# A change to a kernel

A Trainium2 kernel in Tile. Each change is traced through the code before it is run; then its result is given, and at the end why.

## The inputs

From the reference program:

~~~python
D_MODEL = 1024
BATCH = 1
SEQ = 512
DEPTH = 2
HEAD_DIM = 64
BLOCK = 128
ROPE_THETA = 10000.0
EPS = 1e-6
A_HEADS = 8
IDX_HEADS = 4
IDX_DIM = 64
TOPK_MAX = 256
B_Q_HEADS = 8
B_KV_HEADS = 2
WINDOW = 128
C_HEADS = 8
A_WIDTH = A_HEADS * HEAD_DIM
B_WIDTH = B_Q_HEADS * HEAD_DIM
B_KV_WIDTH = B_KV_HEADS * HEAD_DIM
C_WIDTH = C_HEADS * HEAD_DIM
SPLIT_SIZES = (
    A_WIDTH, A_WIDTH, A_WIDTH, A_WIDTH,
    IDX_HEADS * IDX_DIM, IDX_DIM, IDX_HEADS,
    B_WIDTH, B_KV_WIDTH, B_KV_WIDTH, B_WIDTH,
    C_WIDTH, C_WIDTH, C_WIDTH, C_WIDTH,
    D_MODEL, D_MODEL, D_MODEL,
)
D_IN = int(sum(SPLIT_SIZES))
SPLIT_OFFSETS = [int(o) for o in np.cumsum(SPLIT_SIZES)[:-1]]
kernel_name = "hybrid_dsa_swa_stickbreak_gated_trunk"
_drawn_inputs = setup_inputs
def setup_inputs(seed: int = 0) -> dict:
    key = jax.random.key(seed)
    ks = jax.random.split(key, 13)
    f32 = jnp.float32
    def nrm(k, shape, scale):
        return jax.random.normal(k, shape, dtype=f32) * scale
    return {
        "x": nrm(ks[0], (BATCH, SEQ, D_MODEL), 1.0),
        "c": nrm(ks[1], (BATCH, D_MODEL), 1.0),
        "norm_g": 1.0 + nrm(ks[2], (DEPTH, D_MODEL), 0.02),
        "w_ada": nrm(ks[3], (DEPTH, D_MODEL, 3 * D_MODEL), 0.2 * D_MODEL ** -0.5),
        "b_ada": nrm(ks[4], (DEPTH, 3 * D_MODEL), 0.02),
        "w_in": nrm(ks[5], (DEPTH, D_MODEL, D_IN), D_MODEL ** -0.5),
        "sinks": nrm(ks[6], (DEPTH, B_Q_HEADS), 0.5),
        "w_br_a": nrm(ks[7], (DEPTH, A_WIDTH, D_MODEL), A_WIDTH ** -0.5),
        "w_br_b": nrm(ks[8], (DEPTH, B_WIDTH, D_MODEL), B_WIDTH ** -0.5),
        "w_br_c": nrm(ks[9], (DEPTH, C_WIDTH, D_MODEL), C_WIDTH ** -0.5),
        "w_out": nrm(ks[10], (DEPTH, D_MODEL, D_MODEL), D_MODEL ** -0.5),
        "final_g": 1.0 + nrm(ks[11], (D_MODEL,), 0.02),
    }
def setup_inputs(seed=0):
    import zlib
    import numpy as np
    out = dict(_drawn_inputs(seed))
    spreads = {}
    factors = {'norm_g': 8.0,
     'b_ada': 7.485,
     'sinks': 8.0,
     'w_br_a': 4.045,
     'w_br_b': 4.171,
     'final_g': 2.827}
    for name, (base, spread) in spreads.items():
        noise = np.random.default_rng([zlib.crc32(name.encode()), seed]).standard_normal(out[name].shape)
        drawn = base * np.exp(spread * noise) if base else spread * noise
        out[name] = __import__('jax').numpy.asarray(drawn.astype(out[name].dtype))
    for name, factor in factors.items():
        out[name] = (out[name] * factor).astype(out[name].dtype)
    return out
~~~

## The kernel

This version passes the check below. Parts that the changes do not touch are left out, as marked.

~~~python
import heapq
from contextlib import ExitStack
import numpy as np
import concourse.bass as bass
import concourse.tile as tile
from concourse import mybir
from concourse._compat import with_exitstack
import concourse._compat as _compat
def _quiet(msg, *args, **kwargs):
    pass
_compat.warn_once_per_call_stack = _quiet
_compat.log.warn_once_per_call_stack = _quiet
# ... lines 13 to 21 left out
OP = mybir.AluOpType
D = 1024
S = 512
P = 128
# ... lines 26 to 33 left out
SPACE = {"c0": 865, "c1": 7720, "c2": 1802, "a0": 1361, "a1": 13022, "a2": 500, "b0": 2448, "b1": 10119, "b2": 1676, "ag": 12129, "as": 6930, "t": 2422}
# ... lines 35 to 38 left out
NAMES = ("aq", "ak", "av", "ag", "iq", "ik", "iw", "bq", "bk", "bv", "bg", "cq", "ck", "cv", "cg", "ma", "mb", "mc")
OFFS = dict(zip(NAMES, np.cumsum((0,) + SIZES)[:-1].tolist()))
def _cols(name, lo, n):
    return list(range(OFFS[name] + lo, OFFS[name] + lo + n))
FIRST = (
# ... lines 44 to 52 left out
TILES = (
    [("cg2", _cols("cg", 256, 128)), ("cg3", _cols("cg", 384, 128)), ("bk", _cols("bk", 0, 128))]
# ... lines 55 to 57 left out
TIDX = {n: i for i, (n, _) in enumerate(TILES)}
# ... lines 59 to 62 left out
class Weave:
    def __init__(self):
        self.items = []
        self.now = 0.0
        self.events = set()
    def run(self, streams):
        live = [[g, 0.0, None] for g in streams]
        while live:
            done = False
            for st in live:
                if st[1] > self.now:
                    continue
                if st[2] is not None:
                    if not (st[2]() if callable(st[2]) else st[2] in self.events):
                        continue
# ... lines 78 to 87 left out
                elif kind == "need":
                    st[2] = item[1]
                elif kind == "set":
                    self.events.add(item[1])
                else:
                    self.items.append(item[2:])
# ... lines 94 to 100 left out
def by_tile(wv, *gens):
# ... lines 102 to 104 left out
    while live:
        s = next((s for s in live if ready(s)), None)
        if s is None:
            yield need(lambda: any(ready(s) for s in live))
            continue
# ... lines 110 to 112 left out
        except StopIteration:
            live.remove(s)
            continue
        if isinstance(item, list):
            for it in item:
                yield it
        elif item[0] == "need":
# ... lines 120 to 124 left out
class View:
    def __init__(self, tile_, ops, at, dtype):
        self.tile, self.ops, self.at, self.dtype = tile_, ops, at, dtype
# ... lines 128 to 133 left out
    def rearrange(self, how, a):
        assert how == "p (a b) -> p a b"
        n, w = self.at.shape
        at = np.lib.stride_tricks.as_strided(self.at, (n, a, w // a), (self.at.strides[0], self.at.strides[1] * (w // a), self.at.strides[1]))
# ... lines 138 to 140 left out
    def to_broadcast(self, shape):
        return self._with(np.broadcast_to(self.at, shape), self.dtype, "to_broadcast", shape)
    @property
    def shape(self):
        return self.at.shape
    def real(self):
        ap = self.tile.real()
        for name, arg, *more in self.ops:
            ap = ap.rearrange(arg, a=more[0]) if more else getattr(ap, name)(arg)
        return ap
    def region(self):
        whole = self.tile.at
        p0, f0 = divmod(self.at.__array_interface__["data"][0] - whole.__array_interface__["data"][0], whole.shape[1])
        free = list(zip(self.at.strides[1:], self.at.shape[1:]))
        lo = f0 + sum(min(0, s * (n - 1)) for s, n in free)
        hi = f0 + sum(max(0, s * (n - 1)) for s, n in free) + 1
        return p0, p0 + self.at.shape[0], lo, hi
class Place:
    def __init__(self, pool, shape, dtype, ap=None):
        self.pool, self.shape, self.dtype, self.ap = pool, tuple(shape), dtype, ap
        n = 1
        for d in shape[1:]:
            n *= d
        self.at = np.empty((shape[0], n), np.uint8)
# ... lines 165 to 168 left out
    def real(self):
        if self.ap is None:
            self.ap = self.pool.make(self.shape, self.dtype, self.slot)
        return self.ap
    def view(self):
        return View(self, (), self.at.reshape(self.shape), self.dtype)
class Places:
    def __init__(self, name, pool, n):
        self.name, self.pool, self.fixed = name, pool, not n
        self.tiles = []
    def make(self, shape, dtype, slot):
        return self.pool.tile(list(shape), dtype, name=self.name, tag=f"{self.name}_{slot}", bufs=1)
class Instr:
    __slots__ = ("i", "alts", "writes", "reads", "preds", "succs", "left", "est", "tiles", "start", "end", "prio", "bound", "engine", "taken", "hold")
class Way:
    __slots__ = ("op", "args", "kw", "cost", "lag", "mode", "port")
class Recorder:
    PIPE = 0.17
    CROSS = 0.055
    ROUNDS = 5
    def __init__(self, tc, nc, psum, sbuf):
        self.tc, self.nc, self.psum, self.sbuf = tc, nc, psum, sbuf
        self.classes = {}
        self.list = []
        self.real = {"PE": nc.tensor, "ACT": nc.scalar, "DVE": nc.vector, "POOL": nc.gpsimd, "SP": nc.sync}
    def fixed(self, ap):
        return Place(Places("fixed", None, 0), ap.shape, ap.dtype, ap).view()
    def tile(self, tag, shape, dtype=F32):
        if tag not in self.classes:
            self.classes[tag] = Places(tag, self.psum if tag[:3] == "ps_" else self.sbuf, SLOTS.get(tag, 1))
        c = self.classes[tag]
        c.tiles.append(Place(c, shape, dtype))
        return c.tiles[-1].view()
    def engine(self, name):
        rec = self
        class Engine:
            def __getattr__(self, op):
                return lambda *a, **kw: rec.add({name: (op, a, kw)})
        return Engine()
    def add(self, ways):
# ... lines 209 to 215 stand in the diff
        for views, w in ((x.reads, False), (x.writes, True)):
            for v in views:
                t, r = v.tile, v.region()
                if op == "matmul" and w and kw["start"]:
                    r = (r[0], r[1], 0, S)
                keep = []
                for (j, r2, w2) in t.seen:
                    over = r[0] < r2[1] and r2[0] < r[1] and r[2] < r2[3] and r2[2] < r[3]
                    if over and j is not x and (w or w2):
                        x.preds[j.i] = j
                    if not (w and over and r[0] <= r2[0] and r2[1] <= r[1] and r[2] <= r2[2] and r2[3] <= r[3] and j is not x):
                        keep.append((j, r2, w2))
                t.seen = keep + [(x, r, w)]
        x.tiles = list({id(v.tile): v.tile for v in x.reads + x.writes if not v.tile.pool.fixed}.values())
        for j in x.preds.values():
            j.succs.append(x)
        x.alts = {}
        for e, (op, args, kw) in ways.items():
            x.alts[e] = self.price(x, e, op, args, kw)
        x.prio = x.i
        self.list.append(x)
    def price(self, x, engine, op, args, kw):
        y = Way()
        y.op, y.args, y.kw, y.mode, y.port = op, args, kw, None, False
        o = x.writes[0] if x.writes else None
        if op == "preload_act_table_set":
            y.cost = y.lag = 1.3
            return y
        if op == "dma_start":
            n = 1
            for d in (o or x.reads[0]).shape:
                n *= d
            y.cost, y.lag, y.mode = 0.35 if engine == "SP" else 0.1, n * 4 / 365e3, "dma"
            return y
        n = 1
        for d in o.shape[1:]:
# ... lines 252 to 258 stand in the diff
                c, y.mode = 4 * n / 2.4e3 / 2 + 0.03, "c"
                y.cost, y.lag = c, 2 * c + self.PIPE
            else:
                rhs, y.mode = args[2], "m"
                c = 4 * n / 2.4e3 + 0.01 if rhs.dtype == F32 else 0.06 if rhs.dtype == BF16 else 0.4375e-3 * n + 0.007
                y.cost, y.lag = c, c + self.PIPE
            return y
        accum = "accum_out" in kw
        if engine == "ACT":
            b = 0.1 if isinstance(kw.get("bias"), View) or isinstance(kw.get("scale"), View) else 0.0
            c = 0.2 + 0.82e-3 * n + (b if not accum else 0.08) - (0.03 if from_psum else 0)
        elif engine == "DVE":
            y.port = not from_psum and op not in ("max", "match_replace", "memset", "reciprocal")
            if op == "tensor_tensor_scan":
                c = 1.21
            elif op == "max":
                c = 0.15 + 1.05e-3 * args[1].shape[-1]
            elif op == "match_replace":
                c = 0.145 + 1.05e-3 * args[2].shape[-1]
            elif n <= 16:
                c = 0.2 + (0.1 if accum else 0)
            elif op == "tensor_tensor_reduce":
                c = 0.147 + 1.05e-3 * n
            elif from_psum:
                c = 0.147 + 1.05e-3 * n + (0.08 if accum else 0)
            elif op in ("tensor_scalar", "tensor_copy"):
                c = 0.2 + 0.45e-3 * n if op == "tensor_scalar" else 0.15 + 0.5e-3 * n
            elif op == "memset":
# ... lines 287 to 289 left out
        else:
# ... lines 291 to 293 left out
            elif op == "tensor_copy":
                c = 0.2 + 0.82e-3 * n
            elif op == "tensor_scalar":
# ... lines 297 to 299 left out
        y.cost = y.lag = c
        return y
    def forward(self):
        E = {e: {"free": 0.0, "mode": None, "ready": {}, "pend": []} for e in self.real}
        port = dma_free = 0.0
        waiting = {}
        for x in self.list:
            x.left, x.est, x.bound, x.taken = len(x.preds), 0.0, len(x.tiles), False
            for t in x.tiles:
                waiting.setdefault(id(t), []).append(x)
# ... lines 310 to 318 left out
        def give(c):
            while c.given < len(c.tiles) and c.free:
                t = c.tiles[c.given]
                c.given += 1
                if not t.users:
                    continue
# ... lines 325 to 330 left out
        for x in self.list:
# ... lines 332 to 336 left out
        while len(out) < len(self.list):
            best = None
            for name, e in E.items():
                free, pend, ready = e["free"], e["pend"], e["ready"]
                while pend and pend[0][0] <= free + 1e-9:
                    i = heapq.heappop(pend)[1]
                    ready[i] = self.list[i]
                mine = None
                for i in list(ready):
                    x = ready[i]
                    if x.taken:
                        del ready[i]
                        continue
                    y = x.alts[name]
                    at = max(free, port) if y.port else free
                    if len(x.alts) > 1 and self.elsewhere(x, name, at, E, port):
                        continue
# ... lines 354 to 356 left out
                if mine is None or mine[0] > free + 1e-9:
                    while pend and self.list[pend[0][1]].taken:
                        heapq.heappop(pend)
                    if pend:
                        est, i = pend[0]
                        x = self.list[i]
                        at = max(est, port) if x.alts[name].port else est
                        key = (at, x.prio, i)
                        if (mine is None or key < mine) and not (len(x.alts) > 1 and self.elsewhere(x, name, at, E, port)):
                            mine = key
                        elif mine is None:
                            mine = None
                if mine is not None:
                    asked = max(free, self.list[mine[2]].est)
                    if best is None or (mine[0], asked, mine) < best[:3]:
                        best = (mine[0], asked, mine, name)
            assert best is not None, "no instruction may go"
            (at, _, i), name = best[2:]
            e, x = E[name], self.list[i]
            y = x.alts[name]
            x.taken, x.engine = True, name
            e["ready"].pop(i, None)
# ... lines 379 to 385 stand in the diff
            if y.port:
                port = at + hold
            if y.mode == "dma":
                x.end = dma_free = max(at + 1.9, dma_free) + y.lag
            else:
                x.end = at + y.lag + (hold - y.cost)
            out.append(x)
            for s in x.succs:
                s.est = max(s.est, x.end + self.between(x, s))
                s.left -= 1
                offer(s)
            for t in x.tiles:
                t.users -= 1
                t.done = max(t.done, x.end + self.CROSS)
                if t.users == 0:
# ... lines 401 to 403 left out
    def between(self, x, s):
        if x.engine == "PE" and "PE" in s.alts:
            return x.start - x.end
        return 0.0 if list(s.alts) == [x.engine] and x.alts[x.engine].mode != "dma" else self.CROSS
    def elsewhere(self, x, name, at, E, port):
        end = at + x.alts[name].cost
        for o, y in x.alts.items():
            if o != name:
                t = max(E[o]["free"], at, port if y.port else 0.0) + y.cost
# ... lines 413 to 415 left out
    def latest(self, end, out):
        late = {x.i: end - x.hold for x in out}
        after, first = {}, {}
        for x in out:
            for t in x.tiles:
                first.setdefault(id(t), x)
        nxt = {}
        for x in out:
            for t in x.tiles:
                if first[id(t)] is x and t.before is not None:
                    nxt[id(t.before)] = x
        for x in reversed(out):
# ... lines 428 to 431 left out
            if x.engine in after:
                v = min(v, late[after[x.engine]] - x.hold)
# ... lines 434 to 437 left out
            after[x.engine] = x.i
        return late
    def order(self):
        best = None
        for n in range(self.ROUNDS):
            end, out = self.forward()
            if best is None or end < best[0]:
                best = (end, [(x, x.engine) for x in out], [(t, t.slot) for c in self.classes.values() for t in c.tiles])
            late = self.latest(end, out)
            for x in self.list:
                x.prio = late[x.i]
        for t, slot in best[2]:
            t.slot = slot
        return best[1]
    def emit(self, order):
        def real(v):
            return v.real() if isinstance(v, View) else v
# ... lines 455 to 460 stand in the diff
    return ("op", cost, fn, [c + (phase[0],) for c in chunks])
def wait(ns):
    return ("wait", ns)
def need(e):
    return ("need", e)
def put(e):
    return ("set", e)
@with_exitstack
def trunk(ctx, tc, xT, vecs, w_ss, w_gt, w_first, w_t, w_v, w_br, w_o, rope, consts, out):
    nc = tc.nc
    const = ctx.enter_context(tc.tile_pool(name="const", bufs=1))
    sb = ctx.enter_context(tc.tile_pool(name="sb", bufs=1))
    ps = ctx.enter_context(tc.tile_pool(name="ps", bufs=1, space=bass.MemoryType.PSUM))
    dram = ctx.enter_context(tc.tile_pool(name="dram", bufs=1, space=bass.MemoryType.DRAM))
    rec = Recorder(tc, nc, ps, sb)
    PE, ACT, DVE, POOL, SP = (rec.engine(e) for e in ("PE", "ACT", "DVE", "POOL", "SP"))
    def fixed(name, shape, dt=F32):
        return rec.fixed(const.tile(shape, dt, name=name))
    def zbank():
        return rec.tile("ps_z", [P, S])
    def sbank():
        return rec.tile("ps_s", [P, S])
    def ybank():
        return rec.tile("ps_s", [P, S])
    def t512(tag, bufs=None, dt=F32):
# ... lines 486 to 491 stand in the diff
    def cast(out, x, scale=None):
        if scale is None:
            ways = {"ACT": ("copy", (out, x), {}), "DVE": ("tensor_copy", (), dict(out=out, in_=x))}
            if not in_psum(x):
                ways["POOL"] = ("tensor_copy", (), dict(out=out, in_=x))
        else:
            ways = {"ACT": ("activation", (out, x, AF.Copy), dict(scale=scale)), "DVE": ("tensor_scalar", (out, x, scale, None), dict(op0=OP.mult))}
        rec.add(ways)
    def both(out, a, b, op_):
        how = ("tensor_tensor", (), dict(out=out, in0=a, in1=b, op=op_))
        rec.add({"DVE": how} if in_psum(a, b) else {"POOL": how, "DVE": how})
    def fill(out, v):
        rec.add({"POOL": ("memset", (out, v), {}), "DVE": ("memset", (out, v), {})})
    def sq_(out, x):
        how = ("tensor_tensor", (), dict(out=out, in0=x, in1=x, op=OP.mult))
        rec.add({"ACT": ("activation", (out, x, AF.Square), {}), "DVE": how, "POOL": how})
    ACT.preload_act_table_set("natural_log_exp_and_others")
    small = fixed("small", [P, 16 + 40 * L + P], F32)
# ... lines 510 to 516 left out
    nones = fixed("nones", [P, P], F32R)
    DVE.memset(f(nones), -1.0)
    epst = fixed("epst", [P, 1], F32)
    DVE.memset(epst, EPS)
    cs = fixed("cs", [P, 8], F32)
    csr = fixed("csr", [P, D], F32)
    sk8 = fixed("sk8", [P, 8 * L], F32)
    class Chunks:
# ... lines 525 to 530 left out
        def load(self, upto):
            while self.nload < min(upto + 1, len(self.seq)):
# ... lines 533 to 536 left out
                n = src.shape[1]
                t = rec.tile("wstage", [P, S], F32)
# ... lines 539 to 541 left out
        def do_split(self, upto):
            while self.nsplit < min(upto + 1, len(self.seq)):
# ... lines 544 to 546 left out
                if not self.seq[i][1]:
                    t, n = self.raw.pop(i)
                    h = rec.tile("whi", [P, S], F32R)
                    lo = rec.tile("wlo", [P, S], F32R)
                    cast(h[:, :n], t[:, :n])
                    both(lo[:, :n], t[:, :n], f(h[:, :n]), OP.subtract)
                    self.split[i] = (h, lo)
                    self.used.add(i)
                self.nsplit += 1
        def ahead(self, i, first):
            self.load(i + self.LD)
            self.do_split(min(i + self.LS, first + 3))
            self.load(i + self.LD)
        def get(self, i):
            if self.seq[i][1]:
                self.used.add(i)
                return self.raw.pop(i)[0]
            return self.split.pop(i)
    st = {}
    mods = [fixed(f"mods{l}", [P, 24], F32) for l in range(L)]
    amul = [fixed(f"amul{l}", [P, 8], F32) for l in range(L)]
    def dot(l, m, q, w, o):
        DVE.scalar_tensor_tensor(w, w, 1.0, csr[:, S * (q % 2):S * (q % 2) + S], op0=OP.mult, op1=OP.mult, accum_out=o[:, q:q + 1])
        if q % 2:
            DVE.tensor_scalar(mods[l][:, m:m + 1], o[:, q - 1:q], o[:, q:q + 1], b_ada[l][:, m:m + 1], op0=OP.add, op1=OP.add)
    def ada_step(l, j, q, w):
# ... lines 573 to 575 left out
        if q == 3:
            DVE.scalar_tensor_tensor(amul[l][:, j:j + 1], mods[l][:, 8 + j:9 + j], 1.0, g_sb[l][:, j:j + 1], op0=OP.add, op1=OP.mult)
    def ada_ss(l, j, q):
        return op(0, lambda w: ada_step(l, j, q, w), (w_ss[l, j, q], True))
    def ada_load(j):
        st["wada", j] = [rec.tile("Y", [P, 2 * S], F32) for _ in range(2)]
        for i in range(2):
            SP.dma_start(st["wada", j][i].rearrange("p (a b) -> p a b", a=2), w_ss[0, j, 2 * i:2 * i + 2].rearrange("q p s -> p q s"))
    def ada_first(j):
        o = rec.tile("dot", [P, 4], F32)
        for i in range(2):
            w, m = st["wada", j][i], 8 * i + j
            DVE.scalar_tensor_tensor(w, w, 1.0, csr, op0=OP.mult, op1=OP.mult, accum_out=o[:, i:i + 1])
            DVE.tensor_tensor(out=mods[0][:, m:m + 1], in0=o[:, i:i + 1], in1=b_ada[0][:, m:m + 1], op=OP.add)
        DVE.scalar_tensor_tensor(amul[0][:, j:j + 1], mods[0][:, 8 + j:9 + j], 1.0, g_sb[0][:, j:j + 1], op0=OP.add, op1=OP.mult)
# ... lines 591 to 596 left out
    FULL, HALVES = slice(0, S), (slice(0, S // 2), slice(S // 2, S))
    def square(k, xk, cs_):
# ... lines 599 to 601 left out
        else:
# ... lines 603 to 606 left out
            else:
                both(st["sq"][:, cs_], st["sq"][:, cs_], t, OP.add)
    def rstd(cs_):
# ... lines 610 to 612 left out
        mm(p, f(nones), st["sq"][:, cs_], True, False)
        mm(p, f(nones), st["sq7"], False)
# ... lines 615 to 620 left out
    def make_u(l, k, xk, cs_=FULL):
# ... lines 622 to 626 left out
        for o in (st["uh"][k][:, cs_], t):
            rec.add({"ACT": ("activation", (o, xk[:, cs_], AF.Identity), dict(scale=sc, bias=sh)),
                     "DVE": ("tensor_scalar", (o, xk[:, cs_], sc, sh), dict(op0=OP.mult, op1=OP.add))})
        both(st["ul"][k][:, cs_], t, f(st["uh"][k][:, cs_]), OP.subtract)
    def sigmoid_from(z, s=None):
# ... lines 632 to 634 left out
        rec.add({"DVE": how, "POOL": how})
# ... lines 636 to 643 left out
        st[name] = g
    def m_evac(z, name):
        st[name] = sigmoid_from(z, t512("sm", 2))
    def rope_evac(z):
        zs, m2, zc = t512("zs"), t512("m2"), t512("zc")
        cast(zs, z)
# ... lines 650 to 652 left out
        both(m2, m2, sin_t, OP.mult)
        both(zc, zc, m2, OP.add)
        return zc
    H0, H1 = slice(0, 64), slice(64, 128)
    def key_and_value(z):
        zs, m2, zc = t512("zs"), t512("m2"), t512("zc")
        cast(zs, z)
        cast(zc[H0], z[H0])
        SP.dma_start(zc[H1], zs[H0])
        for a, b in ((0, 32), (32, 0), (64, 32), (96, 0)):
            SP.dma_start(m2[a:a + 32], zs[b:b + 32])
        both(zc, zc, cos_t, OP.mult)
        both(m2, m2, sin_t, OP.mult)
        both(zc, zc, m2, OP.add)
        tb = sbank()
        for t in range(4):
            PE.transpose(tb[:, 128 * t:128 * t + 128], zs[:, 128 * t:128 * t + 128], ident)
        v = st["vb"] = rec.tile("vb", [P, 4, P], F32)
        cast(v[:, :, 64:128], tb.rearrange("p (a b) -> p a b", a=4)[:, :, 64:128])
        return zc
    def stack_q(r, scale=None, sbuf=True):
        q = rec.tile("Q", [P, 2, S], F32R)
        for e, (a, b) in enumerate(((H0, H1), (H1, H0))):
            if scale is None:
                cast(q[a, e], r[a])
                both(q[b, e], r[a], f(q[a, e]), OP.subtract)
            else:
                cast(q[a, e], r[a], scale)
                DVE.scalar_tensor_tensor(q[b, e], r[a], scale, f(q[a, e]), op0=OP.mult, op1=OP.subtract)
# ... lines 682 to 691 stand in the diff
        st["nk"] += 1
# ... lines 693 to 699 stand in the diff
        if kind in ("ag", "bg", "cg"):
            gate_evac(z, name)
        elif kind in ("ma", "mb", "mc"):
            m_evac(z, name)
        elif kind == "cq":
            st[name] = stack_q(z, 0.125, sbuf=False)
        elif kind == "ck":
            st[name] = stack_k(z, sbuf=False)
        elif kind in ("aq", "bq", "iq"):
            st[name] = stack_q(rope_evac(z))
        elif kind == "ak":
            st[name] = stack_k(rope_evac(z))
        elif name == "ik":
            r = key_and_value(z)
            kh, kl = st["ki"] = new_kh(), rec.tile("KI", [P, S], F32R)
            cast(kh[:, 0], r)
            both(kl, r, f(kh[:, 0]), OP.subtract)
        elif name == "bk":
            r = rope_evac(z)
            kh, kl = st["kb"] = new_kh(), new_kh()
            for kv, (a, b) in enumerate(((H0, H1), (H1, H0))):
                cast(kh[a, kv], r[a])
                cast(kh[b, kv], f(kh[a, kv]))
                both(kl[a, kv], r[a], f(kh[a, kv]), OP.subtract)
                both(kl[b, kv], r[a], f(kh[a, kv]), OP.subtract)
    def ttile(l, name):
        def half(h):
            def fn(w):
# ... lines 728 to 731 left out
                for i in range(4):
                    k = 4 * h + i
                    wh, wl = hi[:, 128 * i:128 * i + 128], lo[:, 128 * i:128 * i + 128]
                    mm(z, wh, st["uh"][k], k == 0, False)
                    mm(z, wh, st["ul"][k], False, False)
                    mm(z, wl, st["uh"][k], False, k == 7)
# ... lines 738 to 741 left out
    def first_phase(l):
        def prep():
            s4 = [sbank() for _ in range(4)]
            st["first"] = [zbank(), zbank(), sbank(), sbank(), sbank(), sbank(), zbank()]
        yield op(0, prep)
        def mms(k, w, cs_):
            fb = st["first"]
            for i in range(NF):
# ... lines 750 to 752 left out
                mm(z, hi[:, c], uh, k == 0 and cs_.start == 0, False)
                mm(z, hi[:, c], ul, False, False)
                mm(z, lo[:, c], uh, False, k == 7)
# ... lines 756 to 787 left out
    def v_phase(l):
        def prep():
            st["vc"] = rec.tile("vc", [P, 4, S], F32)
            st["va"] = rec.tile("va", [P, 4, S], F32)
# ... lines 792 to 794 left out
        for g in range(3):
            n, o = VGRP[g], VOFF[g]
            for k in range(KT):
                def fn(w, g=g, k=k, n=n, o=o):
# ... lines 799 to 801 left out
                    for t in range(4):
                        z = st["vps"][t]
                        ts = slice(128 * t, 128 * t + 128)
                        mm(z[:, :n], st["uh"][k][:, ts], hi[:, :n], k == 0, False)
                        mm(z[:, :n], st["uh"][k][:, ts], lo[:, :n], False, False)
                        mm(z[:, :n], st["ul"][k][:, ts], hi[:, :n], False, k == 7)
                        if k == 7:
                            for name, a, b, sc in dests:
                                a0, b0 = max(a, o), min(b, o + n)
                                if a0 < b0:
# ... lines 812 to 815 left out
                                    else:
                                        cast(dst, src)
                yield op(1930, fn, (w_v[l, g, k][:, :n], False))
    def indexer():
        def dots(i, h):
            W = 128 * (i + 1)
            def fn():
# ... lines 823 to 825 left out
                kh, kl = st["ki"]
                ts = slice(128 * i, 128 * i + 128)
                mm(p[:, :W], q[:, e, ts], kh[:, 0, :W], True)
                mm(p[:, :W], q[:, e, ts], kl[:, :W], False)
                r = t512("e", 2)
                rec.add({"ACT": ("activation", (r[:, :W], p[:, :W], AF.Relu), {}), "DVE": ("tensor_scalar", (r[:, :W], p[:, :W], 0.0, None), dict(op0=OP.max))})
                if h == 0:
                    st["score", i] = rec.tile(f"score{i}", [P, W], F32)
                s = st["score", i]
                acc = tri0[:, 384 - 128 * i:512] if h == 0 else s
                DVE.scalar_tensor_tensor(s, r[:, :W], st["iw"][:, i, h:h + 1], acc, op0=OP.mult, op1=OP.add)
            return op(2 * W / 2.4, fn)
# ... lines 838 to 844 left out
    def hold_topk(y):
        POOL.tensor_copy(out=m8_tile()[:, 0:1], in_=f(y[:, 0:1]))
    def topk():
        yield need("idx")
        for i in (1, 2, 3):
            for n in range(TOPK // 8):
                def fn(i=i):
                    s = st["score", i]
                    m8 = m8_tile()
                    DVE.max(m8, s)
                    DVE.match_replace(s, m8, s, LOW)
                yield op(0, fn)
                yield wait(SPACE["t"])
            def fin(i=i):
                s = st["score", i]
                DVE.tensor_scalar(s, s, -2.0e38, NEG, op0=OP.is_gt, op1=OP.mult)
            yield op(0, fin)
        yield put("topk")
    def finish_pair(b, p, y):
        t = t512("e", 2)
        DVE.tensor_tensor(out=t, in0=y, in1=st.pop(f"{b}g{p}"), op=OP.mult)
        y2 = rec.tile("Y", [P, 2 * S], F32R)
        yh, yl = y2[:, :S], y2[:, S:]
        cast(yh, t)
        both(yl, t, f(yh), OP.subtract)
# ... lines 870 to 875 stand in the diff
            kh, kl = st[f"ck{p}"]
            zb, pt = [None] * 5, [None] * 5
            for i in (3, 2, 0, 1):
                ts, W = slice(128 * i, 128 * i + 128), 128 * i + 128
                o, first = [None] * 2, [False] * 2
                for e in range(2):
                    bk, c0 = apos(e, i)
                    if zb[bk] is None:
                        zb[bk], first[e] = sbank(), True
                    o[e] = zb[bk][:, c0:c0 + W]
# ... lines 886 to 894 stand in the diff
                u32 = mybir.dt.uint32
                rec.add({"ACT": ("activation", (t, z, AF.Abs), {}),
                         "DVE": ("tensor_scalar", (t.bitcast(u32), z.bitcast(u32), 0x7FFFFFFF, None), dict(op0=OP.bitwise_and))})
                ACT.activation(t, t, AF.Exp, scale=-1.0)
                ACT.activation(t, t, AF.Ln, bias=1.0)
                DVE.scalar_tensor_tensor(t, z, 0.0, t, op0=OP.min, op1=OP.subtract)
                fill(t[:, 511:512], BIG)
                back = t[:, 0:511][:, ::-1]
                DVE.tensor_tensor_scan(back, z[:, 1:512][:, ::-1], back, BIG, op0=OP.add, op1=OP.subtract)
                ACT.activation(t, t, AF.Exp, scale=-1.0)
            st["p", p] = pt
        return op(2700, fn)
    def mixer_c():
        for p in range(4):
            yield need(f"ck{p}")
            yield wait(SPACE["c0"])
# ... lines 911 to 920 left out
    def apos(e, i):
# ... lines 922 to 926 left out
    def keys(b, i):
        return (0, 128 * (i + 1)) if b != "b" else (max(0, 128 * (i - 1)), 256 if i else 128)
    def softmax_qk(b, p):
        def fn():
            q = st[f"{b}q{p}"]
            pos = apos if b == "a" else bpos
            nb = 5 if b == "a" else 4
            banks = [None] * nb
            pt = [None] * nb
            mx = rec.tile("mx", [P, 8], F32)
            nm = rec.tile("nm", [P, 8], F32)
            den = rec.tile("den", [P, 8], F32)
            es = (0, 1)
            for i in (3, 2, 0, 1) if b == "a" else (2, 3, 1, 0):
                ts = slice(128 * i, 128 * i + 128)
                k0, W = keys(b, i)
                o, first = [None] * 2, [False] * 2
                for e in es:
                    bk, c0 = pos(e, i)
                    if banks[bk] is None:
                        banks[bk], pt[bk], first[e] = sbank(), t512("t", 10), True
# ... lines 948 to 964 stand in the diff
                h = 2 * p + e
                es = slice(4 * e, 4 * e + 4)
                if b == "a":
                    DVE.tensor_scalar(nm[:, es], mx[:, es], -0.125, None, op0=OP.mult)
                else:
                    DVE.tensor_scalar(nm[:, es], mx[:, es], sk8[:, 8 * st["l"] + h:8 * st["l"] + h + 1], -0.125, op0=OP.max, op1=OP.mult)
                for i in (3, 2, 1, 0):
                    bk, c0 = pos(e, i)
                    t = pt[bk][:, c0:c0 + keys(b, i)[1]]
                    ACT.activation(t, t, AF.Exp, bias=nm[:, 4 * e + i:4 * e + i + 1], scale=0.125,
                                   accum_out=den[:, 4 * e + i:4 * e + i + 1])
                if b == "b":
                    ACT.activation(mx[:, es], nm[:, es], AF.Exp, bias=sink[:, 8 * st["l"] + h:8 * st["l"] + h + 1])
                    DVE.tensor_tensor(out=den[:, es], in0=den[:, es], in1=mx[:, es], op=OP.add)
                DVE.reciprocal(den[:, es], den[:, es])
                for i in (3, 2, 1, 0):
                    bk, c0 = pos(e, i)
                    t = pt[bk][:, c0:c0 + keys(b, i)[1]]
                    r = den[:, 4 * e + i:4 * e + i + 1]
                    rec.add({"DVE": ("tensor_scalar", (t, t, r, None), dict(op0=OP.mult)), "ACT": ("activation", (t, t, AF.Copy), dict(scale=r))})
            st["p", p] = pt
        return op(1900 if b == "a" else 1400, fn)
    def softmax_tr(b, p):
        def fn():
            pt = st.pop(("p", p))
            pos, tpos = (bpos, btpos) if b == "b" else (apos, cpos)
# ... lines 991 to 995 left out
            for e in range(2):
                for j in range(4):
                    bk, c0 = tpos(e, j)
                    if tb[bk] is None:
                        tb[bk] = sbank()
                    for i in (range(j, min(4, j + 2)) if b == "b" else range(j, 4)):
                        sbk, s0 = pos(e, i)
                        kc = s0 + 128 * j - keys(b, i)[0]
                        PE.transpose(tb[bk][:, c0 + 128 * (i - j):c0 + 128 * (i - j) + 128], pt[sbk][:, kc:kc + 128], ident)
                    left[bk] -= 1
                    if not left[bk]:
                        W = 384 if b == "b" and bk >= 2 else 512
                        PT[bk] = t512("t", 10)
                        cast(PT[bk][:, :W], tb[bk][:, :W])
            st["pt", p] = PT
        return op(1520 if b == "b" else 2180, fn)
    def softmax_pv(b, p):
        def fn():
# ... lines 1014 to 1016 left out
            for j in range(4):
                W = min(256, S - 128 * j) if b == "b" else S - 128 * j
                for e in range(2):
                    bk, c0 = tpos(e, j)
                    h = 2 * p + e
                    c = 64 * (h // 4 if b == "b" else h)
                    mm(y[64 * e:64 * e + 64, 128 * j:128 * j + W], st["v" + b][:, j, c:c + 64], PT[bk][:, c0:c0 + W], j == 0)
# ... lines 1024 to 1046 left out
    def prep_stream(l):
        for b in "cba":
            for p in range(4):
                if (b, p) == ("b", 0):
                    yield need(BKEY)
                    yield ttile(l, "bk")
                if b == "c" and p < 2:
                    yield need("idx")
                elif p >= 2:
                    yield need(f"{b}free{p - 2}")
                elif b == "b":
                    yield need(f"cfree{p + 2}")
                elif b == "a":
# ... lines 1060 to 1072 left out
    def branch_item(l, b, d):
        def fn(w):
            z = zbank()
            hi, lo = w
            for k in range(4):
                yh, yl = st[f"y{b}", k]
                wh, wl = hi[:, 128 * k:128 * k + 128], lo[:, 128 * k:128 * k + 128]
                mm(z, wh, yh, k == 0, False)
                mm(z, wh, yl, False, False)
                mm(z, wl, yh, False, k == 3)
            s = st.pop(f"m{b}{d}")
            if b == "c":
                st["mg", d] = rec.tile(f"xm{d}", [P, S], F32)
# ... lines 1086 to 1089 left out
            both(g, g, s, OP.add)
            if b == "a":
                if d % 4 == 0:
                    st["mh", d // 4] = rec.tile(("vc", "va")[d // 4], [P, 4, S], F32R)
                if d % 2 == 0:
                    st["ml", d // 2] = rec.tile("Q" if d < 4 else "KH", [P, 2, S], F32R)
                mh, ml = st["mh", d // 4][:, d % 4], st["ml", d // 2][:, d % 2]
                cast(mh, g)
                both(ml, g, f(mh), OP.subtract)
# ... lines 1099 to 1119 left out
    def out_phase(l):
        def begin():
            st["xn"] = [None] * KT
            if l + 1 < L:
                st["xsave"] = [rec.fixed(dram.tile([P, S], F32, name=f"xsave{k}")) for k in range(KT)]
        st_src = (lambda d: xT[:, d]) if l == 0 else (lambda d: st["xold"][d])
        yield op(0, begin)
        def mms(d, ws, z, cs_):
            for k in range(KT):
# ... lines 1129 to 1131 left out
                mm(z[:, cs_], wh, mh, k == 0 and cs_.start == 0, False)
                mm(z[:, cs_], wh, ml, False, False)
                mm(z[:, cs_], wl, mh, False, k == 7)
        def load(d):
            xr = t512("G", 2)
            SP.dma_start(xr, st_src(d))
            st["xn"][d] = rec.tile(f"xm{d}", [P, S], F32)
            return xr
        def update(d, z, xr, cs_):
            xn = st["xn"][d]
            DVE.scalar_tensor_tensor(xn[:, cs_], z[:, cs_], mods[l][:, 16 + d:17 + d], xr[:, cs_], op0=OP.mult, op1=OP.add)
            square(d, xn, cs_)
            if l + 1 == L:
                w, gd = xn[:, cs_], fg_sb[:, d:d + 1]
                rec.add({"ACT": ("activation", (w, w, AF.Copy), dict(scale=gd)), "DVE": ("tensor_scalar", (w, w, gd, None), dict(op0=OP.mult))})
# ... lines 1147 to 1149 left out
        def after(cs_):
# ... lines 1151 to 1158 left out
            for g in range(4):
                o = t512("t", 10)
                for i in range(2):
                    d = 2 * g + i
                    both(o[:, 256 * i:256 * i + 256], st["xn"][d][:, cs_], st["rstd"][:, cs_], OP.mult)
# ... lines 1164 to 1185 left out
    def start():
        st["uh"], st["ul"] = [None] * KT, [None] * KT
        st["warm"] = ybank()
        for _ in range(WARM):
            mm(st["warm"][:, :P], f(nones), f(nones), True)
        e = fixed("e", [P, 8], F32)
        ACT.activation(e, csb, AF.Exp, scale=-1.0)
        DVE.tensor_scalar(e, e, 1.0e38, 1.0, op0=OP.min, op1=OP.add)
        DVE.reciprocal(e, e)
        DVE.tensor_tensor(out=cs, in0=csb, in1=e, op=OP.mult)
        for h in range(2):
# ... lines 1197 to 1199 left out
            mm(p, f(nones), d, True)
            ACT.activation(csr[:, S * h:S * h + S], p, AF.Copy, scale=-1.0)
        POOL.tensor_scalar(sk8, sink, 8.0, None, op0=OP.mult)
        xx = [rec.tile(t, [P, 4, S], F32) for t in ("vc", "va")]
        x = st["x"] = [xx[k // 4][:, k % 4] for k in range(KT)]
        nb = st["nbank"] = st["rstd"] = sbank()
        def norm(cs_):
# ... lines 1207 to 1209 left out
            for k in range(0, KT, 2):
                t = t512("t", 10)
                a, b = t[:, :S // 2], t[:, S // 2:]
                ACT.activation(t.rearrange("p (a b) -> p a b", a=2), xx[k // 4][:, k % 4:k % 4 + 2, cs_], AF.Square)
                if cs_.start == 0:
                    if k:
                        DVE.tensor_tensor(out=t, in0=t, in1=prev, op=OP.add)
                    if k == 6:
                        DVE.tensor_tensor(out=a, in0=a, in1=b, op=OP.add)
                        mm(nb[:, cs_], f(nones), a, True)
                else:
                    both(a, a, b, OP.add)
                    mm(nb[:, cs_], f(nones), a, False, k == 6)
                prev = t
            rstd_of(nb[:, cs_])
        def busy(n, v):
            for _ in range(n):
                mm(st["warm"][:, :P], f(nones), v[:, :P], True)
# ... lines 1228 to 1247 left out
    sin_t = cos_t = tri0 = band = ident_b = cmask_b = None
    def load_consts():
        nonlocal sin_t, cos_t, tri0, band, ident_b, cmask_b
        late = f(st["uh"][4][:, 0:1])
        rt = fixed("rt", [P, 2, S], F32)
        POOL.tensor_copy(out=rt[:, 0, 0:1], in_=late)
        SP.dma_start(rt, rope)
        cos_t, sin_t = rt[:, 0], rt[:, 1]
        cb = fixed("cb", [P, 768], F32)
        POOL.tensor_copy(out=cb[:, 0:1], in_=late)
        SP.dma_start(cb, consts[:, :768])
        tri0, band = cb[:, 0:512], cb[:, 512:768]
        cc = t512("t", 10)[:, :128]
        POOL.tensor_copy(out=cc[:, 0:1], in_=late)
        SP.dma_start(cc, consts[:, 768:896])
        ident_b = fixed("ident_b", [P, P], BF16)
        POOL.tensor_copy(out=ident_b, in_=ident)
        cmask_b = fixed("cmask_b", [P, P], BF16)
        POOL.tensor_copy(out=cmask_b, in_=cc[:, :P])
# ... lines 1267 to 1281 left out
    seq = [c for _, chunks in wv.items for c in chunks]
    ch = Chunks(seq)
    pos = 0
    for fn, chunks in wv.items:
        first = pos
        for _ in chunks:
            ch.ahead(pos, first)
            pos += 1
        args = [ch.get(pos - len(chunks) + i) for i in range(len(chunks))]
        fn(*args)
    rec.emit(rec.order())
def _layout(inputs):
    a = {n: np.asarray(v) for n, v in inputs.items()}
# ... lines 1295 to 1299 left out
    A["xT"] = np.ascontiguousarray(x[0].T.reshape(KT, P, S).transpose(1, 0, 2))
# ... lines 1301 to 1303 left out
    wa = np.ascontiguousarray(a["w_ada"].reshape(L, 2, S, 3, KT, P).transpose(3, 0, 4, 1, 5, 2))
    A["w_ss"] = np.ascontiguousarray(wa[0:2].transpose(1, 2, 0, 3, 4, 5)).reshape(L, KT, 4, P, S)
    A["w_gt"] = wa[2]
    wi = a["w_in"].reshape(L, KT, P, -1)
    first = np.array([c for _, cc in FIRST for c in cc])
    A["w_first"] = np.ascontiguousarray(wi[:, :, :, first])
# ... lines 1310 to 1323 left out
    ang = (np.arange(S, dtype=f32)[None, :] * inv[:, None]).astype(f32)
# ... lines 1325 to 1327 left out
    tri0 = np.zeros((P, 512), f32)
    tri0[:, 384:] = np.where(q <= r, 0, NEG)
# ... lines 1330 to 1332 left out
    A["consts"] = np.concatenate([tri0, band, cmask], 1).astype(f32)
    return A
def kernel(**inputs):
# ... lines 1336 to 1339 left out
    t = {n: nc.dram_tensor("in_" + n, v.shape, mybir.dt.from_np(v.dtype), kind="ExternalInput").ap() for n, v in A.items()}
    o = nc.dram_tensor("out_0", (P, KT, S), F32, kind="ExternalOutput").ap()
# ... lines 1342 to 1344 left out
    r = run_bass_kernel_spmd(nc, [{"in_" + n: v for n, v in A.items()}], core_ids=[0])
    y = np.asarray(r.results[0]["out_0"])
    return np.ascontiguousarray(y.transpose(2, 1, 0).reshape(1, S, D))
~~~

## The check

Each version is built for the chip and then run in the instruction-level simulator with its race detector on. The run must end, and the outputs must be finite and agree with the reference within bounds. A version can fail by a data race, a semaphore race, a deadlock, NaN or inf, wrong values, a read of memory that it has not written, or a refusal by the build. The simulator fills memory that was never written with NaN and refuses most reads of bytes that still belong to an earlier tile. Tile gives a tile its slot at its first write; tiles of one tag take their slots in the order in which the code first writes them, while other ready work may be reordered; a deadlock over slots is found when the kernel is built. The race detector takes semaphore waits and drains, with what follows from them, as order. Queue order serves between TensorE's matmuls and transposes, except in the row-tile case below; on another engine it does not order a compute instruction's write after an earlier compute instruction's read, whatever the distance. It also counts as data races, when nothing orders them, two engines on one PSUM bank and 32-partition quadrant, reads included; two matmuls from different row tiles of one tiling mode into one bank and quadrant; and two Pool instructions in which different Q7 cores both read or both write the same 16 partitions, the cores being counted from each operand's start partition. A wait on an engine's compute instruction covers its earlier compute instructions. Most reads of SBUF or PSUM bytes last written under another tensor's name are refused, padding included.

## Change 1, to the kernel above

~~~diff
--- before.py
+++ after.py
@@ -209,7 +209,10 @@
         x = Instr()
         x.i = len(self.list)
         op, args, kw = next(iter(ways.values()))
-        named = [("out" if "out" not in kw and n == 0 else n, v) for n, v in enumerate(args)] + list(kw.items())
+        if op == "pairs":
+            named = [(("out", "in", "in")[n], v) for q in args for n, v in enumerate(q)]
+        else:
+            named = [("out" if "out" not in kw and n == 0 else n, v) for n, v in enumerate(args)] + list(kw.items())
         x.writes = [v for n, v in named if isinstance(v, View) and n in ("out", "accum_out")]
         x.reads = [v for n, v in named if isinstance(v, View) and n not in ("out", "accum_out")]
         x.preds, x.succs = {}, []
@@ -252,7 +255,11 @@
             n *= d
         from_psum = any(v.tile.pool.name[:3] == "ps_" for v in x.reads)
         if engine == "PE":
-            if op == "transpose":
+            if op == "pairs":
+                w = [q[2].shape[-1] for q in args]
+                c, y.mode = 0.095 + sum(max(0.112, 0.4375e-3 * max(v) + 0.007) for v in zip(w[::2], w[1::2])), "r"
+                y.cost, y.lag = c, c + self.PIPE
+            elif op == "transpose":
                 c, y.mode = 0.109, "t"
                 y.cost, y.lag = c, c + self.PIPE
             elif args[1].shape[-1] == 64:
@@ -379,7 +386,7 @@
             hold = y.cost
             if name == "PE":
                 if e["mode"] is not None and y.mode != e["mode"]:
-                    hold += 0.095 if "c" in (y.mode, e["mode"]) else 0.0
+                    hold += 0.095 if {"c", "r"} & {y.mode, e["mode"]} else 0.0
                 e["mode"] = y.mode
             x.start, x.hold = at, hold
             e["free"] = at + hold
@@ -455,6 +462,10 @@
         with self.tc.manual_schedule():
             for x, engine in order:
                 y = x.alts[engine]
+                if y.op == "pairs":
+                    for q in y.args:
+                        self.real[engine].matmul(*[real(a) for a in q], start=False, stop=True, skip_group_check=True)
+                    continue
                 getattr(self.real[engine], y.op)(*[real(a) for a in y.args], **{k: real(v) for k, v in y.kw.items()})
 phase = [0]
 def op(cost, fn, *chunks):
@@ -486,6 +497,8 @@
         return rec.tile(tag, [P, S], dt)
     def mm(o, lhsT, rhs, start, stop=True):
         PE.matmul(o, lhsT, rhs, start=start, stop=stop, skip_group_check=True)
+    def pairs(quads):
+        rec.add({"PE": ("pairs", tuple(quads), {})})
     f = lambda ap: ap.bitcast(F32)
     def in_psum(*views):
         return any(v.tile.pool.name[:3] == "ps_" for v in views)
@@ -682,10 +695,7 @@
         return q
     def new_kh():
         return rec.tile("KH", [P, 2, S], F32R)
-    klow = [fixed(f"klow{i}", [P, 2, S], F32R) for i in range(2)]
-    for kz in klow:
-        POOL.memset(f(kz[H1, 0]), 0.0)
-        POOL.memset(f(kz[H0, 1]), 0.0)
+    klow = [fixed(f"klow{i}", [P, S], F32R) for i in range(2)]
     st["nk"] = 0
     def stack_k(r, sbuf=True):
         kh, kl = new_kh(), klow[st["nk"] % 2]
@@ -693,7 +703,7 @@
         for e, (a, b) in enumerate(((H0, H1), (H1, H0))):
             cast(kh[a, e], r[a])
             cast(kh[b, e], f(kh[a, e]))
-            both(kl[a, e], r[a], f(kh[a, e]), OP.subtract)
+            both(kl[a], r[a], f(kh[a, e]), OP.subtract)
         return kh, kl
     def evac(name, z):
         kind = name[:2] if name[2:] else name
@@ -870,6 +880,15 @@
         st[f"y{b}", p] = (yh, yl)
     def cpos(e, j):
         return ((3 * e, 0), (1 + 3 * e, 0), (2, 256 * e), (1 + 3 * e, 384))[j]
+    def low_parts(q, kl, pos, banks, b):
+        quads = []
+        for ij in ((1, 0), (3, 3), (2, 2), (0, 1)):
+            for e, i in enumerate(ij):
+                k0, W = keys(b, i)
+                bk, c0 = pos(e, i)
+                hp = (H0, H1)[e]
+                quads.append((banks[bk][:, c0:c0 + W], q[hp, e, 128 * i:128 * i + 128], kl(e)[hp, k0:k0 + W]))
+        pairs(quads)
     def c_qk(p):
         def fn():
             q = st[f"cq{p}"]
@@ -886,9 +905,8 @@
                 for e in range(2):
                     mm(o[e], q[:, e, ts], kh[:, e, :W], first[e])
                 for e in range(2):
-                    mm(o[e], q[:, e, ts], kl[:, e, :W], False)
-                for e in range(2):
                     mm(o[e][:, W - 128:], ident_b, cmask_b, False)
+            low_parts(q, lambda e: kl, apos, zb, "c")
             for bk in (0, 3, 1, 4, 2):
                 z = zb[bk]
                 t = pt[bk] = t512("t", 10)
@@ -948,17 +966,21 @@
                     o[e] = banks[bk][:, c0:c0 + W]
                 if b == "a":
                     kh, kl = st[f"ak{p}"]
-                    mask = st["score", i] if i else tri0[:, 384:512]
                 else:
                     kh, kl = st["kb"]
                     kv = p // 2
+                for e in es:
+                    mm(o[e], q[:, e, ts], kh[:, e if b == "a" else kv][:, k0:k0 + W], first[e])
+            low_parts(q, lambda e: kl if b == "a" else kl[:, kv], pos, banks, b)
+            for i in (3, 2, 0, 1) if b == "a" else (2, 3, 1, 0):
+                k0, W = keys(b, i)
+                if b == "a":
+                    mask = st["score", i] if i else tri0[:, 384:512]
+                else:
                     mask = band if i else band[:, 128:256]
                 for e in es:
-                    mm(o[e], q[:, e, ts], kh[:, e if b == "a" else kv][:, k0:k0 + W], first[e])
-                for e in es:
-                    mm(o[e], q[:, e, ts], kl[:, e if b == "a" else kv][:, k0:k0 + W], False)
-                for e in es:
                     bk, c0 = pos(e, i)
+                    o[e] = banks[bk][:, c0:c0 + W]
                     DVE.tensor_tensor_reduce(out=pt[bk][:, c0:c0 + W], in0=o[e], in1=mask, scale=1.0, scalar=LOW,
                                              op0=OP.add, op1=OP.max, accum_out=mx[:, 4 * e + i:4 * e + i + 1])
             for e in range(2):
~~~

### Trace

1. The hunks, in order.
- `add`: for `"pairs"`, element 0 of each quad is a write, elements 1 and 2 are reads.
- `price`: a cost and mode `"r"` for `"pairs"`.
- `forward`: mode-switch cost; timing only.
- `emit`: eight back-to-back `matmul(..., start=False, stop=True, skip_group_check=True)`.
- `pairs(quads)`: records one PE item.
- `klow`: `[P, 2, S]` becomes `[P, S]`; the two POOL memsets go.
- `stack_k`: the low key goes to `kl[a]`.
- `low_parts`: K=64 matmuls, `q[hp, e, ...]` against `kl(e)[hp, ...]`, into `ps_s` banks.
- `c_qk`: the K=128 low matmul is replaced by `low_parts` after the loop.
- `softmax_qk`: the same, and the `tensor_tensor_reduce` reads move to a second loop.

2. Recorder. `pairs` gives `args` as eight tuples and `kw = {}`. The line `if op == "matmul" and w and kw["start"]` is skipped for `"pairs"`, which is right because none of them clears bits. `j is not x` prevents self-edges. In `price`, `w[::2]` and `w[1::2]` have four entries each. `from_psum` looks at q and kl only. Nothing here raises.

3. Who writes `klow`? In `stack_k`, e=0 writes `kl[H0]` = r[H0] − kh[H0,0], and e=1 writes `kl[H1]` = r[H1] − kh[H1,1]. All 128 partitions by 512 columns are written before `low_parts` reads `kl[hp, k0:k0+W]`. The zeros once served the other half of a K=128 read, and that read is gone. The memsets carried no waits that anything else used. For a, the inputs r[a] and kh[a,e] start on the same partition as the output.

4. The sum. `stack_q` puts the high query in `q[a, e]` and the low query in `q[b, e]`. `kh[:, e]` holds the high key in both halves, so the remaining matmul gives qh·kh + ql·kh. The old low matmul gave qh·kl, plus ql·0.
- New, e=0: `q[H0, 0]` is qh of head 0, and `kl[H0]` is its low key.
- New, e=1: `q[H1, 1]` is qh of head 1, and `kl[H1]` is its low key.
For a and c the sum is unchanged.

5. Branch b. `kl[a, kv]` and `kl[b, kv]` both hold the low key of group kv, so `kl[:, kv][hp]` is valid for either `hp`. The old matmul also added ql·kl. That term is now dropped; it is a product of two rounding residues, and a and c never carried it. The lambda names `kv`, which is bound by the first loop for b and never evaluated for a, because the conditional returns `kl` first.

6. Coverage and widths. `ij` runs (1,0), (3,3), (2,2), (0,1), so e=0 takes i = 1, 3, 2, 0 and e=1 takes i = 0, 3, 2, 1: each (e, i) once. For a and c, `keys` gives k0=0 and W = 128, 256, 384, 512, equal to `128 * i + 128` in `c_qk`. For b: (0,128), (0,256), (128,256), (256,256), all inside 512.

7. Written-bits. Is any bank cleared between its high matmul and the pair? `first[e]` is true only on the first matmul into a freshly taken bank (`if zb[bk] is None`). Later high matmuls find clear bits and overwrite. All pairs come after the loop with `start=False` and M=128, onto columns whose bits the high matmul set, so they add. In `c_qk` the mask matmul now precedes the low part; the sum is the same up to rounding. Every `tensor_tensor_reduce` stands after `low_parts`, so each reads a finished score.

8. Slots. Before the change all 5 (or 4) `ps_s` banks of a call could be released in stages for a and b; now all are held until the pairs finish. The slot counts are left out. In `c_qk` all five were already held until the loop `for bk in (0, 3, 1, 4, 2)`, and `prep` in `first_phase` holds four `sbank()` tiles in `st["first"]`. So five live banks of the tag are shown by the passing code. The `"t"` tiles `pt[bk]` are now first written in the second loop, in the same i order as their creation, after the pairs.

9. Row tiles. The new matmuls have K=64: e=0 starts at partition 0, e=1 at partition 64. The Trainium skill's TensorE page says the row of the tile position follows the operands' start partition, so these are two row tiles of one tiling mode. Output is 128 partitions, all four quadrants. Its PSUM page states that different row tiles may not access one bank at the same time and that software must order them. The check counts two such matmuls into one bank and quadrant as a race, and queue order does not serve. No distance is exempted. The eight matmuls are emitted with nothing between them, and Tile orders two TensorE writes by queue only. The question: does any bank receive a pair matmul from e=0 and one from e=1?

10. Counting banks for a and c. The widths per head are 512, 384, 256 and 128, or 1280 columns; two heads take 2560 = 5 × 512. `zb` has five entries and `nb = 5`, so all five banks are full. With each bank holding one head only, 1280 columns need three banks per head, six in all. Five banks therefore force a bank shared by e=0 and e=1, whatever the left-out `apos` body is. The printed `cpos` shows the packing style: `(2, 256 * e)` puts both heads in bank 2.

11. Which matmuls share it? Each i=3 block fills a bank. Each 384 block needs a 128 block beside it, leaving both 256 blocks (i=1) in one bank; the body of `apos` decides only which 128 goes with which 384. The i=1 blocks are (e=0, i=1), first of the eight, and (e=1, i=1), last of the eight. The order `(1, 0) ... (0, 1)` spreads them six matmuls apart. Both write partitions 0 to 127 of the same bank at columns 256 apart. Different columns of one bank and quadrant still count.

12. Is there a wait between matmul 1 and matmul 8? Matmuls 2 to 8 read q and kl written by other engines, and a semaphore wait on those producers could sit among them. Such a wait covers the producer's history, and the producers of q and kl precede the pairs; none of them follows matmul 1. The first DVE read of these banks comes after the pairs. The six matmuls between are all of the same K=64 mode, with no drain. Nothing printed orders the two writes.

13. Branch b: widths 128 + 3 × 256 = 896 per head fit in two banks per head of the four; `bpos` is left out, so no claim is made.

14. Weighing. Values, coverage, written-bits and unwritten reads close in steps 3 to 7. The build has no printed ground to refuse; fp32r operands at K=64 on partitions 0 and 64 match in start partition. The fault of steps 10 to 12 arises on every call of `c_qk` and of `softmax_qk` for a, on any schedule. The residual doubt is whether the build inserts a wait between overlapping-bank writes, or the detector limits the rule to nearby matmuls; the check as stated does neither. The forecast is a PSUM bank race at the first such call.

Verdict before the run: it fails with a data race (chance of passing: 33 in 100).

### Result

The version failed with a data race.

~~~text
PsumBankConflict: PSUM bank conflict (core 0): PE WRITE(ps_s_1450) and the earlier PE WRITE(ps_s_1450) both use PSUM bank 7, partitions 0-31, and nothing orders them: the earlier instruction is PE instruction #637 and engine PE is only synchronized with PE instructions through #600. PSUM collision: two Tensor Engine matmuls from different row tiles (stationary operands at SBUF partitions 0 and 64, tiling mode 64x128) write the same PSUM bank quadrant (partitions 0-127 and 0-127) without ordering. The PE array runs different row tiles of one tiling mode concurrently; on trn2 this is NRT error 1004 (PSUM_COLLISION) at 4 or more fp32 columns per matmul and silently wrong sums at 1-2 columns.
Prior Instruction I-1457 :  PE Matmult wait:S[DVE_49]>=205 out=[dt.float32@ps_s_1450_set:[[512, 128], [1, 256]]] in=[dt.float32r@klow0_76_set:[[512, 64], [1, 256]], dt.float32r@Q_1359_set+128:[[1024, 64], [1, 128]]] start_tensor_calc=False stop_tensor_calc=True tile_size=(64, 128) tile_position=(0, 0) 
Current Instruction I-1464 :  PE Matmult out=[dt.float32@ps_s_1450_set+256:[[512, 128], [1, 256]]] in=[dt.float32r@klow0_76_set+32768:[[512, 64], [1, 256]], dt.float32r@Q_1359_set+66176:[[1024, 64], [1, 128]]] start_tensor_calc=False stop_tensor_calc=True tile_size=(64, 128) tile_position=(64, 0) 
~~~

## Trying a fix

Steps 9 to 12 found it: I-1457 is the e=0, i=1 quad at partition 0, I-1464 the e=1, i=1 quad at partition 64, both in ps_s_1450, bank 7. One of them must leave the 64-row mode; e=1 keeps its mate's rows free.

~~~diff
--- before.py
+++ after.py
@@ -696,5 +696,7 @@
     def new_kh():
         return rec.tile("KH", [P, 2, S], F32R)
-    klow = [fixed(f"klow{i}", [P, S], F32R) for i in range(2)]
+    klow = [fixed(f"klow{i}", [P, S + S // 2], F32R) for i in range(2)]
+    for kz in klow:
+        POOL.memset(f(kz[H0, S:]), 0.0)
     st["nk"] = 0
     def stack_k(r, sbuf=True):
@@ -704,5 +706,6 @@
             cast(kh[a, e], r[a])
             cast(kh[b, e], f(kh[a, e]))
-            both(kl[a], r[a], f(kh[a, e]), OP.subtract)
+            both(kl[a, :S], r[a], f(kh[a, e]), OP.subtract)
+        both(kl[H1, S:], r[H1, :S // 2], f(kh[H1, 1, :S // 2]), OP.subtract)
         return kh, kl
     def evac(name, z):
@@ -883,4 +886,5 @@
     def low_parts(q, kl, pos, banks, b):
         quads = []
+        mixed = {pos(0, n)[0] for n in range(4)}
         for ij in ((1, 0), (3, 3), (2, 2), (0, 1)):
             for e, i in enumerate(ij):
@@ -888,5 +892,9 @@
                 bk, c0 = pos(e, i)
                 hp = (H0, H1)[e]
-                quads.append((banks[bk][:, c0:c0 + W], q[hp, e, 128 * i:128 * i + 128], kl(e)[hp, k0:k0 + W]))
+                if e and bk in mixed:
+                    s0 = k0 if b == "b" else S
+                    quads.insert(0, (banks[bk][:, c0:c0 + W], q[:, e, 128 * i:128 * i + 128], kl(e)[:, s0:s0 + W]))
+                else:
+                    quads.append((banks[bk][:, c0:c0 + W], q[hp, e, 128 * i:128 * i + 128], kl(e)[hp, k0:k0 + W]))
         pairs(quads)
     def c_qk(p):
~~~

In a bank that both heads use, e=1 now runs first with 128 rows against a copy whose lower half is zero, so only e=0 writes it in 64-row mode. The high matmuls already precede pairs this way. The copy is 256 columns, enough for i=1; both klow tiles stay smaller than before the change. For b the full-row read is the old one. The remaining risk is left-out indexing or another use of klow. Chance of passing: 85 in 100.

The patched version passed the check.

The passing run confirms the cure for a and c: in the shared bank the e=1 low write now uses all 128 rows, only the e=0 low write is in 64-row mode, and the race is gone. The version was not run on a chip. For a and c it gives up the 64-row form of one quad of eight, (e=1, i=1), and leaves its mate (e=0, i=0) without a partner. So "e=1 keeps its mate's rows free" is wrong: in its new form this quad takes all 128 rows. "One of them must leave the 64-row mode" is too strong: a real wait would also do. Whether b takes the `mixed` branch rests on the left-out `bpos`. `price` still costs the eight quads as four pairs.

## Why change 1 failed

The rule comes from the message and the Trainium skill's "PSUM — Partial Sum Buffer": different row tiles of one tiling mode may not write one bank and quadrant at once, and software must order them. The original kernel shared this bank too, but its low matmuls were K=128, where queue order serves.

On a chip an overlap means error 1004 at this width. Whether these two overlap with six matmuls between them is not run.

The trace in hindsight. Steps 10 and 11 decided it: the column count fixed the shared bank without the left-out `apos` body, and the message confirms the pair.

Step 11, "six matmuls apart": the two are seven positions apart, with six between, as step 12 has it.

Both doubts of step 14 are settled: the build put no wait between the two writes, and the detector applied the rule at that distance. Step 1 calls the `forward` hunk "timing only", which is too narrow: `forward` chooses the issue order and the slots from these costs, though never against a recorded dependency. Step 8's "all five were already held" for `c_qk` and "five live banks of the tag are shown by the passing code" do not follow: the recorder ties a bank's readers only to that bank's own matmuls, so before the change a `c_qk` bank could be read and freed before the fifth was written, while one `pairs` item needs all five at once. The slot counts are left out, and the build found no deadlock. Step 13 left `bpos` open, and the patched version does not settle it: its test of `mixed` serves either layout.

To carry over. When K=128 matmuls are split into K=64 matmuls on partitions 0 and 64, list the PSUM bank and quadrants each one writes, using column totals where the layout is not visible. Two writes from different row tiles of one tiling mode into one bank and quadrant need a wait or an explicit drain between them, or a change that ends the conflict, such as separate banks or a K=128 form for one of them, since spacing in the queue does not count as order for the check.
